# A change to a kernel

A Trainium2 kernel in raw Bass. Each change is traced through the code before it is run; then its result is given, and at the end why.

## The inputs

From the reference program:

~~~python
D_MODEL = 1024
BATCH = 1
SEQ = 256
DEPTH = 2
N_MIXERS = 2
N_ATTN_LAYERS = (DEPTH + 1) // 2
N_SSM_LAYERS = DEPTH // 2
HEAD_DIM = 64
N_HEADS = D_MODEL // (2 * HEAD_DIM)
Q_BLOCK = 128
REL_BUCKETS = 32
REL_MAX_DIST = 128
GROUP_CH = 16
GROUPS = D_MODEL // GROUP_CH
SSM_STATE = 64
SSM_CHUNK = 128
D_FF = 2816
FFN_RESIDUAL = 0.5
PLE_DIM = 256
N_NORMS = 8
RMS_EPS = 1e-6
NEG_INF = -1e30
DEPTH_2 = 1
N_Q_HEADS = 8
N_KV_HEADS = 2
WINDOW = 128
ATT_BLOCK = 128
N_BUCKETS = 32
MAX_DISTANCE = 128
REC_HEADS = 4
REC_KEY_DIM = 128
REC_VAL_DIM = 128
REC_CHUNK = 64
EPS = 1e-6
ATT_Q_W = N_Q_HEADS * HEAD_DIM
ATT_KV_W = N_KV_HEADS * HEAD_DIM
REC_K_W = REC_HEADS * REC_KEY_DIM
REC_V_W = REC_HEADS * REC_VAL_DIM
IN_W = ATT_Q_W + 2 * ATT_KV_W + 2 * REC_K_W + 2 * REC_V_W + 2 * D_MODEL
_drawn_inputs = setup_inputs
def setup_inputs(seed=0):
    out = dict(first_inputs(seed))
    for name, value in second_inputs(seed + 1).items():
        if name != "x":
            out[name + "_2"] = value
    return out
def setup_inputs(seed=0):
    import zlib
    import numpy as np
    out = dict(_drawn_inputs(seed))
    spreads = {}
    factors = {'ssm_lam_re': 64.0,
     'ssm_b_re': 2.856,
     'ssm_b_im': 2.865,
     'ssm_c_re': 2.846,
     'ssm_c_im': 2.875,
     'ssm_b_glu': 8.0,
     'rel_bias_2': 3.139,
     'norm_ffn1_2': 6.564,
     'norm_mix_2': 4.636,
     'attn_sinks_2': 64.0,
     'rec_norm_2': 34.198,
     'norm_ffn2_2': 6.859,
     'norm_ple_2': 64.0,
     'w_ple_gate_2': 2.921}
    for name, (base, spread) in spreads.items():
        noise = np.random.default_rng([zlib.crc32(name.encode()), seed]).standard_normal(out[name].shape)
        drawn = base * np.exp(spread * noise) if base else spread * noise
        out[name] = __import__('jax').numpy.asarray(drawn.astype(out[name].dtype))
    for name, factor in factors.items():
        out[name] = (out[name] * factor).astype(out[name].dtype)
    return out
~~~

## The kernel

This version passes the check below. Parts that the changes do not touch are left out, as marked.

~~~python
import math
from contextlib import ExitStack
import numpy as np
import concourse.bass as bass
from concourse import mybir
D = 1024
S = 256
FF = 2816
NF = FF // 128
U = 2048
HU = U // 2
NRAW = 2
NSPLIT = 4
# ... lines 14 to 22 left out
ATTN_AT, PLE_AT, GLU_AT, MIX_AT = 66, (164, 322, 518), 240, 398
# ... lines 24 to 31 left out
PLACED, STORED = 5, 12
# ... lines 33 to 37 left out
LINEARS = ("ffn0", "v0", "v2", "v3", "wo", "ffn1", "proj0", "gate0", "ffn2", "glu1", "glu2", "ffn3", "proj1", "gate1", "ffn4",
           "w_out", "ffn5", "proj2", "gate2")
BEFORE = ("", "ffn0", "wo", "ffn1", "gate0", "ffn2", "glu2", "ffn3", "gate1", "ffn4", "w_out", "ffn5", "gate2")
# ... lines 41 to 43 left out
LO, HI = slice(0, 512), slice(512, D)
def up_at(n, j):
    return FFN_AT[n] + (4 + 6 * (j - 1) if j else 0)
def down_at(n, f):
# ... lines 48 to 54 stand in the diff
SCORE_AT = [j + 2 for j in QK_AT]
def up_bank(n, j):
    return (0, 4)[min(j, 1)] if n != 1 else (4, 6)[min(j, 1)]
def turn_bank(n):
# ... lines 59 to 73 left out
def counts(per):
# ... lines 75 to 77 left out
    return lambda k, h, i=None: base[k] + h * per[k] + (per[k] if i is None else i + 1)
N_SQ1 = [2 * (k in POST) for k in range(N_SET)]
n_sq_first = counts([n + 2 for n in N_SQ1])
def n_sq(k, h, i=None):
# ... lines 82 to 84 left out
    i = n + 1 if i is None else i
    return n_sq_first(k, 0, 0) + (h * n + i if i < n else n + 2 * h + i)
n_yg = counts(N_SQ1)
n_x = counts([0] + [2] * 12)
# ... lines 89 to 91 left out
n_tr = counts([1 if k == PLACED else 0 if k == STORED else 2 for k in range(N_SET)])
n_part = counts([2 * (k in GATED) for k in range(N_SET)])
n_ev = counts([0 if k in (PLACED, STORED) else 2 for k in range(N_SET)])
# ... lines 95 to 97 left out
    def wait_ge(self, s, n):
        if self.seen.get(id(s), 0) < n:
            self.seen[id(s)] = n
            self.e.wait_ge(s, n)
class Weave:
# ... lines 103 to 106 left out
    def fill(self, n=1):
        while n and self.tasks:
            t = self.tasks.pop(0)
            if next(t, t) is not t:
# ... lines 111 to 120 left out
class Ahead:
    def __init__(self):
        self.n, self.done = 0, -1
    def upto(self, v):
        while self.n <= min(v + AHEAD, N_HALF - 1) and (self.n < NSPLIT or self.n - NSPLIT <= self.done):
            self.n += 1
            yield self.n - 1
def program(nc, w, rows, cols, pT, b1c, ssm_s, ssm_b, ssm_c, ssm_cc, oh, idn, eo, x, out, scr):
# ... lines 129 to 132 left out
    with ctx:
# ... lines 134 to 138 left out
        whi = sb("whi", [128, NSPLIT, HU], f32r)
        wlo = sb("wlo", [128, NSPLIT, HU], f32r)
        X = sb("X", [128, 2, D])
        xn = sb("xn", [128, 2, D])
# ... lines 143 to 150 left out
        gr = sb("gr", [128, 2, D])
# ... lines 152 to 161 left out
        PS = ctx.enter_context(nc.psum_tensor("PS", [128, 8, 512], f32))
# ... lines 163 to 182 left out
        def groups(kts, head, tail):
            g = [list(range(head))] + [[k] for k in range(head, kts - tail)] + [list(range(kts - tail, kts))]
# ... lines 185 to 199 left out
        s_hi, s_lo, s_used, s_y, s_half = (sem(n) for n in ("s_hi", "s_lo", "s_used", "s_y", "s_half"))
        s_gu, s_silu, s_hm, s_hT, s_hhi, s_hlo = (sem(n) for n in ("s_gu", "s_silu", "s_hm", "s_hT", "s_hhi", "s_hlo"))
        s_sq, s_yg, s_ms, s_r1, s_X, s_r2, s_xn = (sem(n) for n in ("s_sq", "s_yg", "s_ms", "s_r1", "s_X", "s_r2", "s_xn"))
# ... lines 203 to 213 left out
        s_perm, s_u, s_tg, s_in, s_st, s_ys, s_gelu, s_ghi, s_glo, s_z1, s_z2 = (
            sem(n) for n in ("s_perm", "s_u", "s_tg", "s_in", "s_st", "s_ys", "s_gelu", "s_ghi", "s_glo",
# ... lines 216 to 298 left out
        z1 = cut(2 * D).rearrange("p (h n) -> p h n", h=2)
# ... lines 300 to 349 left out
        M_PAIR = MIX_AT + 38
        PROJECTED = ((1, 0), (1, 2), (1, 4), (0, 0), (0, 2), (0, 4), (1, 6), (0, 6))
        M_OUT = MIX_AT + 46
        def m_half(j):
            return MIX_AT + 18 + 2 * (j + (j > 4) + (j > 6) + (j == 4) + (j == 6))
        def take_turns(k, steps, hooks={}):
            at = [0, 0]
            for i, h in enumerate(ORDER_DEFER if k in DEFER else ORDER):
# ... lines 358 to 362 left out
        def parts_of(u):
            n = HU // len(G_COLS[u])
            return [(slice(n * i, n * i + n), c) for i, c in enumerate(G_COLS[u])]
        def y_ready(q, k, h, low=False):
            name = BEFORE[k]
            if low:
                q.wait_ge(s_half, 2 * [n for n in LINEARS if n[0] != "v"].index(name) + h + 1)
            elif h:
                q.wait_ge(s_used, LAST[name] + 1)
            else:
                q.wait_ge(s_y, LINEARS.index(name) + 1)
        def sync(sp):
            q = Waits(sp)
            at = [1]
            def weights(v):
                while at[0] <= min((v + AHEAD - 1) // 2 + NRAW, N_HALF // 2 - 1):
                    u = at[0]
                    at[0] += 1
                    if u >= NRAW:
                        q.wait_ge(s_lo, 2 * (u - NRAW) + 1)
                        q.wait_ge(s_lo0, 2)
                    sp.dma_start(raw[:, u % NRAW, :], w[u]).then_inc(s_raw[u % NRAW], 16)
            def row(i):
                sp.dma_start(gr[:, i % 2, :], rows[i:i + 1, :].to_broadcast([128, D])).then_inc(s_row[i % 2], 16)
            def settle_rows(k):
                if k:
                    weights(LAST[BEFORE[k]] - 1)
# ... lines 390 to 395 left out
            def bias_in(k):
                if k:
                    q.wait_ge(s_X, n_x(8, 1))
                sp.dma_start(b_tab[0:32, 0:b_nh[k]], b_src[k]).then_inc(l_tab[k], 16)
                sp.dma_start(b_oh[0:32, :], oh).then_inc(l_tab[k], 16)
            def bias_out(k):
                weights(up_at(4 * k, 1) + 3)
                q.wait_ge(s_vec, (2, 5)[k])
                sp.dma_start(scr[k, 0:b_nh[k], :], b_vec[0:b_nh[k], :]).then_inc(s_scr, 16)
                weights(up_at(4 * k, 2) + 2)
                q.wait_ge(s_scr, 16 * k + 16)
                for i, (a, o, n) in enumerate(((0, 0, 256), (256, 128, 128))):
                    src = bass.AP(tensor=scr.tensor, offset=scr.offset + k * 16 * 384 + o, ap=[[1, 128], [384, b_nh[k]], [1, n]])
                    sp.dma_start(big[k][:, :, a:a + n], src).then_inc(l_big[k], 16)
            def ple_in(layer):
                q.wait_ge(s_X, n_x((2, 6, 10)[layer], 1))
# ... lines 412 to 416 left out
            weights(-AHEAD - 1)
            weights(0)
# ... lines 419 to 425 left out
            for i, d in enumerate((z_lre, z_lim, z_ldt, dsk)):
# ... lines 427 to 430 left out
            weights(up_at(1, 0))
            for i, d in enumerate(s_b):
# ... lines 433 to 435 left out
            weights(up_at(2, 0))
            q.wait_ge(s_sq, n_sq(4, 1))
            for i, d in enumerate(c0):
                sp.dma_start(d, ssm_c[i]).then_inc(l_bc, 16)
            weights(LAST["ffn2"] - 1)
# ... lines 441 to 447 stand in the diff
            q.wait_ge(s_z2, 4)
            row(ROW_GLU[1] + 2)
            settle_rows(6)
            ple_in(1)
# ... lines 452 to 459 left out
            weights(N_HALF)
            for h in range(2):
                for i, f in enumerate((LO, HI)):
# ... lines 463 to 465 left out
        def gpsimd(g):
# ... lines 467 to 479 left out
            def post_r(k, h):
                if k in POST:
                    if k == PLACED:
# ... lines 483 to 496 left out
            def link(i, done=s_gc):
                if done is s_gc:
# ... lines 499 to 502 left out
            def clear():
                q.wait_ge(s_X, n_x(2, 1))
# ... lines 505 to 564 left out
            q.wait_ge(s_X, n_x(9, 1))
# ... lines 566 to 570 left out
        def scalar(a):
            q = Waits(a)
            bg, ahead = Weave(), Ahead()
            def use(v):
                for u in ahead.upto(v):
                    if u:
                        q.wait_ge(s_raw[u // 2 % NRAW], 16 * (u // 2 // NRAW + 1))
                    else:
                        q.wait_ge(s_first, 16)
                    if u >= NSPLIT:
                        q.wait_ge(s_used, u - NSPLIT + 1)
                    hi, src = whi[:, u % NSPLIT, :], raw[:, u // 2 % NRAW, u % 2 * HU:u % 2 * HU + HU]
                    if u not in G_COLS:
                        a.activation(hi, src, ACT.Copy).then_inc(s_hi, 1)
                        continue
                    q.wait_ge(l_ct, 16)
                    for f, c in parts_of(u):
                        e = a.activation(hi[:, f], src[:, f], ACT.Copy, scale=ct[:, c:c + 1])
                        if u == 0:
                            e.then_inc(s_hi0, 1)
                    if u:
                        e.then_inc(s_hi, 1)
            def half_unit(v, n=1):
                use(v)
                ahead.done = v
                bg.fill(n)
            def linear(name, kts, head=1, tail=1, finish=None, there=None, n_fill=1):
                v0 = LAST[name] - kts + 1
                for ks in groups(kts, head, tail):
                    for k in ks:
                        use(v0 + k)
                        if there:
                            there(k)
                    if finish and ks[0] == 0:
                        finish()
                    ahead.done = v0 + ks[-1]
                    bg.fill(n_fill)
# ... lines 608 to 628 left out
            def load_table(f):
                q.wait_ge(s_mh, 1)
                a.activation(warm, mh[:, 0:1], f)
            def load_sigmoid(k):
                if k == 5:
                    load_table(ACT.Sigmoid)
            def squares2(k, h):
# ... lines 636 to 638 left out
                for i, f in enumerate((LO, HI)):
                    if k:
                        q.wait_ge(s_X, n_x(k, h, i))
# ... lines 642 to 685 left out
            def ffn(n):
                k = 2 * n
                def silu(j, h):
# ... lines 689 to 691 left out
                    if h:
                        q.wait_ge(s_used, up_at(n, j) + 4)
# ... lines 694 to 698 left out
                def hidden_hi(j):
                    J = NJ * n + j
                    q.wait_ge(s_hT, J + 1)
                    if j >= 2:
                        q.wait_ge(s_used, down_at(n, 2 * j - 3) + 1)
# ... lines 704 to 724 left out
                use(down_at(n, NF - 2))
                use(down_at(n, NF - 1))
# ... lines 727 to 730 left out
            def ple(layer):
                k = (3, 7, 11)[layer]
                v0 = LAST[f"proj{layer}"] - 1
                def projected(h):
                    if h:
                        q.wait_ge(s_used, LAST[f"proj{layer}"] + 1)
# ... lines 737 to 745 left out
                use(v0)
# ... lines 747 to 749 left out
                use(v0 + 1)
                projected(1)
                ahead.done = v0 + 1
                linear(f"gate{layer}", 8, head=2, tail=2, finish=rest, there=load_sigmoid)
            def exponential(h):
# ... lines 755 to 759 left out
                for m in range(2):
                    for c, (l, z) in enumerate(RNG):
# ... lines 762 to 778 left out
            def query_key(h):
                b = 4 + h % 2
                q.wait_ge(s_used, ATTN_AT + QK_AT[h] + 2)
                a.activation(turned(q_t[:, h, :]), in128(PS[:, b, 0:S]), ACT.Copy, scale=0.125)
                a.activation(k_t[:, h, :], PS[:, b, S:2 * S], ACT.Copy).then_inc(s_qk, 1)
            def values(name, bank, cols, out):
                for h in range(2):
                    if h:
                        q.wait_ge(s_used, LAST[name] + 1)
# ... lines 788 to 790 left out
            def attention():
# ... lines 792 to 802 left out
                linear("v0", 4, head=4, tail=0, finish=lambda: evict_hi(1, 1))
                use(ATTN_AT + 4)
                values("v0", 0, slice(0, 512), slice(0, 512))
                for j in range(4, 30):
                    if j == 18:
                        values("v2", 2, slice(0, 256), slice(512, 768))
                    if j == 24:
                        values("v3", 2, slice(256, 512), slice(768, 1024))
                    heads(j)
                    half_unit(ATTN_AT + j)
# ... lines 813 to 815 left out
                for j in (30, 31):
                    use(ATTN_AT + j)
                ahead.done = ATTN_AT + 31
# ... lines 819 to 862 left out
            def s5():
                use(GLU_AT)
                for m in range(2):
                    q.wait_ge(s_sc, 2 * m)
                    q.wait_ge(s_rho, 1)
                    r = rho[:, 16 * m:16 * m + 16][:, :, None]
                    if m == 0:
# ... lines 870 to 875 stand in the diff
                        q.wait_ge(s_ys, 2 * m + g + 1)
                        d = gelu[m][:, 512 * g:512 * g + 512].rearrange("p (v q c) -> p q v c", v=T, q=4)
                        y = PS[:, 4 * m + g, :].rearrange("p (q v c) -> p q v c", v=T, q=4)
                        a.activation(d, y, ACT.Gelu_apprx_tanh).then_inc(s_gelu, 1)
                    for g in range(2):
                        q.wait_ge(s_tg, 2 * m + g + 1)
# ... lines 882 to 889 stand in the diff
                    half_unit(v0[0])
                    half_unit(v0[0] + 1)
                    v0[0] += 2
                    return v0[0]
# ... lines 894 to 955 left out
                def sliding():
                    for j in range(4):
# ... lines 958 to 965 left out
                        for i in range(2):
                            for c, (l, z) in enumerate(RNG):
# ... lines 968 to 986 left out
                for j in range(2):
                    q.wait_ge(s_used, pair())
                    a.activation(fq[:, 2 * j:2 * j + 2, :], two(pair_bank(n)), ACT.Sigmoid).then_inc(m_sf, 1)
                    n += 1
                for j in range(2):
                    q.wait_ge(s_used, pair())
# ... lines 993 to 996 left out
                for j in range(2):
                    q.wait_ge(s_used, pair())
# ... lines 999 to 1001 left out
                q.wait_ge(s_used, v0[0] + 1)
# ... lines 1003 to 1005 left out
                q.wait_ge(s_used, v0[0] + 2)
# ... lines 1007 to 1013 left out
                q.wait_ge(s_used, v0[0])
# ... lines 1015 to 1017 left out
                for j in range(8):
                    while j < 2 and "d" not in done:
                        bg.fill()
                    if j in (4, 6):
                        q.wait_ge(s_used, pair())
# ... lines 1023 to 1027 left out
                    q.wait_ge(s_used, pair())
# ... lines 1029 to 1046 left out
                q.wait_ge(s_used, v0[0])
# ... lines 1048 to 1080 left out
        def vector(v):
# ... lines 1082 to 1084 left out
            def use(u0):
                for u in ahead.upto(u0):
                    if u:
                        q.wait_ge(s_hi, u)
                    hi = whi[:, u % NSPLIT, :]
                    src = raw[:, u // 2 % NRAW, u % 2 * HU:u % 2 * HU + HU]
                    lo = wlo[:, u % NSPLIT, :]
                    if u not in G_COLS:
                        v.tensor_tensor(lo, src, hi.bitcast(f32), SUB).then_inc(s_lo, 1)
                        continue
                    q.wait_ge(l_ct, 16)
                    for n, (f, c) in enumerate(parts_of(u)):
                        if u == 0:
                            q.wait_ge(s_hi0, n + 1)
                        e = v.scalar_tensor_tensor(lo[:, f], src[:, f], ct[:, c:c + 1], hi[:, f].bitcast(f32), MUL, SUB)
                        if u == 0:
                            e.then_inc(s_lo0, 1)
                    if u:
                        e.then_inc(s_lo, 1)
# ... lines 1104 to 1107 left out
            def linear(name, kts, head=1, tail=1, finish=None, there=None, n_fill=1):
                v0 = LAST[name] - kts + 1
                for ks in groups(kts, head, tail):
                    for k in ks:
                        use(v0 + k)
                        if there:
                            there(k)
                    if finish and ks[0] == 0:
                        finish()
                    ahead.done = v0 + ks[-1]
                    bg.fill(n_fill)
# ... lines 1119 to 1154 left out
            def add_x(k, h):
# ... lines 1156 to 1159 left out
                else:
                    q.wait_ge(s_X, n_x(k - 1, h))
# ... lines 1162 to 1167 left out
                for i, f in enumerate((LO, HI)):
# ... lines 1169 to 1172 left out
                    v.scalar_tensor_tensor(X[:, h, f], src[:, f], by, X[:, h, f], MUL, ADD).then_inc(s_X, 1)
# ... lines 1174 to 1326 left out
            def head_lo(h):
                hi, lo = o_place[h]
                q.wait_ge(a_oh, h + 1)
                v.tensor_tensor(lo, PS[:, o_bank(h), 0:S], hi.bitcast(f32), SUB).then_inc(a_ol, 1)
            def attention():
# ... lines 1332 to 1342 left out
                linear("v0", 4, head=4, tail=0, finish=lambda: evict_lo(1, 1))
                for j in range(4, 30):
                    heads(j)
                    half_unit(ATTN_AT + j)
# ... lines 1347 to 1357 left out
                for j in (30, 31):
                    use(ATTN_AT + j)
                ahead.done = ATTN_AT + 31
# ... lines 1361 to 1478 left out
            def s5():
                q.wait_ge(s_rot, 1)
                def low(m):
                    for g in range(2):
# ... lines 1483 to 1489 stand in the diff
                    xi = PS[:, 4 * m:4 * m + 4, :].rearrange("p b (i k n) -> p (b i) k n", i=4, k=2)[:, :, :, 0:NCH - 1]
                    co, si = (rot[:, c, i16, :][:, :, None, :].to_broadcast([128, 16, 2, NCH]) for c in range(2))
                    link(v.memset(t[:, :, :, 0:1], 0.0))
                    for z, n, zb in ((0, 4, None), (4, 4, 0), (8, 4, 8), (12, 4, 12)) if m == 0 else ((0, 8, 0), (8, 8, 8)):
# ... lines 1494 to 1497 left out
                        if zb is not None:
                            link(v.tensor_tensor(b[:, zb:z + n, :, f], xi[:, zb:z + n], si[:, zb:z + n, :, f], MUL), s_xr)
                    after_own()
                    q.wait_ge(s_xr, (3, 5)[m])
                    link(v.tensor_tensor(t[:, :, 0, f], t[:, :, 0, f], b[:, :, 1, f], ADD))
# ... lines 1503 to 1508 stand in the diff
                        flat_ = [a.rearrange("p i n -> p (i n)") for a in (turn_b[m][:, k], decay, chunk[m][:, k])]
                        v.tensor_tensor_scan(*flat_, 0.0, MUL, ADD).then_inc(s_sc, 1)
                    q.wait_ge(s_sc, 2 * m + 2)
# ... lines 1512 to 1517 left out
                    for z in (slice(0, 8), slice(8, 16)):
                        link(v.tensor_tensor(t[:, z], b[:, z], co[:, z], MUL))
                        after_own()
                        link(v.tensor_tensor(b[:, z], b[:, z], si[:, z], MUL))
# ... lines 1522 to 1528 stand in the diff
                        q.wait_ge(s_used, LAST["glu1"] + 1)
# ... lines 1530 to 1536 stand in the diff
                        y_ready(q, 6, h, i == 0)
                        v.tensor_tensor(xn[:, h, f], PS[:, 4 * h + i, :], g[:, f], ADD).then_inc(s_z2, 1)
            def mixers():
                v0, done = [MIX_AT], set()
# ... lines 1541 to 1662 left out
                def sliding():
                    for j in range(4):
# ... lines 1665 to 1673 left out
                        for c, (l, z) in enumerate(RNG):
# ... lines 1675 to 1689 left out
                        for c, (l, z) in enumerate(RNG):
# ... lines 1691 to 1750 left out
                for i in range(8):
# ... lines 1752 to 1759 left out
                    for j in () if m else (j0, j0 + 1):
                        q.wait_ge(s_used, v0[0])
# ... lines 1762 to 1769 left out
                linear("w_out", 8, tail=2)
# ... lines 1771 to 1808 left out
        def tensor(pe):
            q = Waits(pe)
            bg = Weave()
            def mm(o, l, r, start, stop):
                return pe.matmul(o, l, r, start=start, stop=stop)
            def mm_add(o, l, r):
                return pe.matmul(o, l, r, start=False, stop=True, skip_group_check=True)
            def weight(u):
                if u:
                    q.wait_ge(s_lo, u)
                else:
                    q.wait_ge(s_lo0, 2)
                return whi[:, u % NSPLIT, :], wlo[:, u % NSPLIT, :]
            def run(parts, base, last, by_half=None, finish=None, step=2, between=None):
                for h in range(2):
                    if between and h:
                        between()
                    if last:
                        for c in range(2):
                            for u, ahi, alo, first, end in parts:
                                hi, lo = weight(u)
                                l_hi, l_lo = ahi[:, 128 * h:128 * h + 128], alo[:, 128 * h:128 * h + 128]
                                for i, (l, r) in enumerate(((l_hi, hi), (l_hi, lo), (l_lo, hi))):
                                    e = mm(PS[:, base + step * h + c, :], l, r[:, 512 * c:512 * c + 512], first and i == 0, end and i == 2)
                                if h and c:
                                    e.then_inc(s_used, 1)
                                elif end:
                                    e.then_inc((s_y if c else s_half), 1)
                        continue
                    if by_half is not None:
                        q.wait_ge(s_xhi, n_ev(by_half, h, 0))
                        if h:
                            q.wait_ge(s_xlo, n_ev(by_half, h, 0))
                    for low in (False, True) if by_half is not None and not h else (None,):
                        if low:
                            if finish:
                                finish()
                            q.wait_ge(s_xlo, n_ev(by_half, h, 0))
                        for u, ahi, alo, first, end in parts:
                            hi, lo = weight(u)
                            l_hi, l_lo = ahi[:, 128 * h:128 * h + 128], alo[:, 128 * h:128 * h + 128]
                            for i, (l, r) in enumerate(((l_hi, hi), (l_hi, lo), (l_lo, hi))):
                                if low is None or low == (i == 2):
                                    for c in range(2):
                                        e = mm(PS[:, base + step * h + c, :], l, r[:, 512 * c:512 * c + 512], first and i == 0, end and i == 2)
                            if low is False:
                                continue
                            if h:
                                e.then_inc(s_used, 1)
            def linear(name, acts, base=0, head=1, tail=1, by_half=None, finish=None, ready=None, n_fill=1, step=2, between=None, after=None):
                kts = len(acts)
                v0 = LAST[name] - kts + 1
                for ks in groups(kts, head, tail):
                    parts = []
                    for k in ks:
                        if len(ks) == 1:
                            weight(v0 + k)
                        parts.append((v0 + k, *acts[k], k == 0, k == kts - 1))
                        if ready:
                            ready(k)
                    first = by_half is not None and ks[0] == 0
                    run(parts, base, ks[-1] == kts - 1, by_half if first else None, finish if first else None, step, None if ks[0] else between)
                    if first:
                        q.wait_ge(s_xlo, n_ev(by_half, 1))
                    bg.fill(n_fill)
                    if after:
                        after(ks[-1])
            def half_unit(u, o):
                hi, lo = (a.rearrange("p (k n) -> p k n", k=8) for a in weight(u))
                for k in range(8):
                    mm(o, hi[:, k, :], xhi[:, k, :], k == 0, False)
                    mm(o, hi[:, k, :], xlo[:, k, :], False, False)
                    e = mm(o, lo[:, k, :], xhi[:, k, :], False, k == 7)
                e.then_inc(s_used, 1)
            def first_half_unit(u, o, settled):
                hi, lo = (a.rearrange("p (k n) -> p k n", k=8) for a in weight(u))
                for k in range(8):
                    q.wait_ge(s_xhi, n_ev(settled, 1, k // 4))
                    mm(o, hi[:, k, :], xhi[:, k, :], k == 0, False)
                    mm(o, lo[:, k, :], xhi[:, k, :], False, False)
                for k in range(8):
                    q.wait_ge(s_xlo, n_ev(settled, 1, k // 4))
                    e = mm(o, hi[:, k, :], xlo[:, k, :], False, k == 7)
                e.then_inc(s_used, 1)
            x_acts = [(xhi[:, k, :], xlo[:, k, :]) for k in range(8)]
            p_acts = [(phi[:, k, :], plo[:, k, :]) for k in range(2)]
            def fill_in(b, u, n):
                hi, _ = weight(u)
                for _ in range(n):
                    mm(PS[:, b, :], hi[:, 0:128], hi[:, 0:512], True, True)
            def turn_idle(k, b, s, n, products=4):
                q.wait_ge(s, n)
                fill_in(b, LAST[BEFORE[k]] + 1, products)
            def meanwhile(k, h):
                b = tr_bank(k, h, 0)
                if h and k not in DEFER:
                    if k == PLACED:
                        return
                    fill_in(b, LAST[BEFORE[k]] + 1, 4)
                    return
# ... lines 1909 to 1917 stand in the diff
                q.wait_ge(l_id, 16)
                if k not in FOLDED and not (h and k in DEFER):
                    meanwhile(k, h)
                if k == PLACED:
# ... lines 1922 to 1932 left out
                for kq in range(2):
                    if k == 0:
                        q.wait_ge(l_x[h], 16)
                    elif k in FOLDED:
                        q.wait_ge(s_X, n_x(k, h, kq))
# ... lines 1938 to 1948 left out
            def start(n):
                k = 2 * n
                if k in GATED:
                    b = tr_bank(k, 0, 0)
                    q.wait_ge(s_gate, n_part(k, 0, 1))
                    turn_idle(k, b, s_sq, n_sq(k, 0, 1), 3)
                    turn_idle(k, b, s_r1, n_r1(k, 0), 3)
                transposed(k, 0)
            def ffn(n):
                k = 2 * n
                def up(j):
                    v0, b = up_at(n, j), up_bank(n, j)
                    for tiles in tiles_of(n, j):
                        pairs = [tiles[i:i + 2] for i in range(0, len(tiles), 2)]
                        for h in range(2):
# ... lines 1964 to 1968 left out
                            if n == 0 and j == 0 and h == 0 and tiles == (0,):
                                hi, lo = (a[:, 0, :].rearrange("p (k n) -> p k n", k=2) for a in (whi, wlo))
                                q.wait_ge(s_xlo, n_ev(k, 0, 0))
                                for z in range(2):
                                    q.wait_ge(s_hi0, z + 1)
                                    mm(o, xhi[:, z, 0:128], hi[:, z, :], z == 0, False)
                                    mm(o, xlo[:, z, 0:128], hi[:, z, :], False, False)
                                for z in range(2):
                                    q.wait_ge(s_lo0, z + 1)
                                    mm(o, xhi[:, z, 0:128], lo[:, z, :], False, False)
                                continue
                            for pair in pairs:
                                for low in (False, True):
                                    for i in pair:
                                        if j == 0 and h == 0 and tiles == (0, 1) and i == 1 and not low:
                                            transposed(k, 1)
                                        if j == 0:
                                            q.wait_ge(s_xlo if low else s_xhi, n_ev(k, h, i // 2))
                                        hi, lo = (a.rearrange("p (k n) -> p k n", k=2) for a in weight(v0 + i))
                                        for z in range(2):
                                            kt = 2 * i + z
                                            l_hi, l_lo = (a[:, kt, 128 * h:128 * h + 128] for a in (xhi, xlo))
                                            if low:
                                                e = mm(o, l_lo, hi[:, z, :], False, kt == 7)
                                            else:
                                                mm(o, l_hi, hi[:, z, :], kt == 0, False)
                                                mm(o, l_hi, lo[:, z, :], False, False)
                                        if low and h:
                                            e.then_inc(s_used, 1)
                                            bg.fill()
                                        elif low and i == 3:
# ... lines 2000 to 2012 left out
                def part(f):
                    q.wait_ge(s_hlo, NJ * n + f // 2 + 1)
                    return down_at(n, f), hhi[:, f % 4, :], hlo[:, f % 4, :], f == 0, f == NF - 1
                up(0)
                for j in range(1, NJ):
                    up(j)
                    for f in (2 * j - 2, 2 * j - 1):
                        weight(down_at(n, f))
                        run([part(f)], 0, False)
# ... lines 2022 to 2024 left out
                run([part(NF - 2), part(NF - 1)], 0, True)
            def ple(layer):
                k = (3, 7, 11)[layer]
                v0 = LAST[f"proj{layer}"] - 1
                q.wait_ge(s_plo, layer + 1)
                for i in range(2):
                    if i:
                        transposed(k, 0)
                    hi, lo = weight(v0 + i)
                    for h in range(2):
                        l_hi, l_lo = (a[:, 128 * h:128 * h + 128] for a in p_acts[i])
                        for c in range(2):
                            f = slice(512 * c, 512 * c + 512)
                            for z, (l, r) in enumerate(((l_hi, hi), (l_hi, lo), (l_lo, hi))):
                                e = mm(PS[:, 4 + 2 * h + c, :], l, r[:, f], i == 0 and z == 0, i == 1 and z == 2)
                            if h and c:
                                e.then_inc(s_used, 1)
# ... lines 2042 to 2044 left out
                linear(f"gate{layer}", x_acts, 4, head=2, tail=2, by_half=k, finish=lambda: transposed(k, 1),
# ... lines 2046 to 2083 left out
            def attention():
                def values(name, cols, bank, ns, last, by_half=None):
                    w_n = cols.stop - cols.start
                    per = HU // w_n
                    for h in range(2):
                        for low, n in [(b, n) for b in (False, True) for n in ns] if by_half is not None and not h else [(None, n) for n in ns]:
                            if low is not True and by_half is not None:
                                q.wait_ge(s_xhi, n_ev(by_half, h, n // 2))
                            if low is not False and by_half is not None:
                                q.wait_ge(s_xlo, n_ev(by_half, h, n // 2))
                            if low is False and h == 0 and n == 2:
                                transposed(1, 1)
                            u = LAST[name] - 8 // per + 1 + n
                            hi, lo = (a.rearrange("p (k n) -> p k n", k=per) for a in weight(u))
                            for k in range(per):
                                kt = per * n + k
                                l_hi, l_lo = (a[:, 128 * h:128 * h + 128] for a in x_acts[kt])
                                for i, (l, r) in enumerate(((l_hi, hi), (l_hi, lo), (l_lo, hi))):
                                    if low is None or low == (i == 2):
                                        e = mm(PS[:, bank + h, cols], l, r[:, k, :], kt + i == 0, kt == 7 and i == 2)
                            if low is False:
                                continue
                            if h:
                                e.then_inc(s_used, 1)
# ... lines 2108 to 2119 left out
                for h in range(8):
                    if h == 6:
                        for n in range(2):
                            values("v2", slice(0, 256), 2, (n,), n == 1)
# ... lines 2124 to 2127 left out
                    for n in range(2):
                        half_unit(ATTN_AT + QK_AT[h] + n, PS[:, b, S * n:S * n + S])
                        heads(QK_AT[h] + n)
                for n in range(2):
                    values("v3", slice(256, 512), 2, (n,), n == 1)
                    heads(22 + n)
                q.wait_ge(s_qk, 8)
                linear("wo", o_place, 4, tail=2, step=-2, ready=lambda k: q.wait_ge(a_ol, k + 1),
                       between=lambda: q.wait_ge(s_vv, 6), after=lambda k: heads(24 + k))
# ... lines 2137 to 2168 left out
            def s5():
                for n in (1, 2):
                    q.wait_ge(s_u, n)
                    fill_in(0, GLU_AT, 3)
# ... lines 2173 to 2193 left out
                def from_states(m, half=None):
                    whole, turned_ = chunk[m], turn_b[m]
                    if m == 0:
                        terms = ((1, 0, whole[:, 0]), (1, 1, whole[:, 1]), (2, 1, turned_[:, 0]), (3, 0, turned_[:, 1]))
                    else:
                        terms = ((4 + 2 * half, 0, whole[:, 0]), (5 + 2 * half, 1, whole[:, 1]))
                    for ready, k, state in terms:
                        q.wait_ge(s_st, ready)
                        for i in range(8 * half, 8 * half + 8) if m else range(16):
                            e = mm_add(yb(m, i), state[:, i, :], cst[:, k, 16 * m + i, :, :].rearrange("p v n -> p (v n)"))
                            if i % 8 == 7 and ready == terms[-1][0]:
                                e.then_inc(s_ys, 1)
                def gelu_turned(m, g):
                    q.wait_ge(s_gelu, 2 * m + g + 1)
# ... lines 2208 to 2226 stand in the diff
                    n -= 2
                    if n >= 0:
                        s, c = ((m_sf, n + 1) if n < 2 else (m_q, n - 1) if n < 4 else (m_aq, n - 3) if n < 6 else
                                (m_ak, 1) if n == 6 else (m_av, 1) if n == 7 else None) if n < 8 else (
# ... lines 2231 to 2395 left out
                hi, lo = weight(u0[0] + 1)
                for h in range(2):
                    o = PS[:, 4 + nb[0] % 2, 128 * h:128 * h + 128]
                    for k in range(8):
                        f = slice(128 * k, 128 * k + 128)
                        l_hi, l_lo = (z[:, k, 128 * h:128 * h + 128] for z in (xhi, xlo))
                        mm(o, l_hi, hi[:, f], k == 0, False)
                        mm(o, l_hi, lo[:, f], False, False)
                        e = mm(o, l_lo, hi[:, f], False, k == 7)
                e.then_inc(s_used, 1)
# ... lines 2406 to 2408 left out
                for c in range(4):
                    hi, lo = weight(u0[0])
                    u0[0] += 1
                    for k in range(2):
                        kt = 2 * c + k
                        f = slice(512 * k, 512 * k + 512)
                        for h in range(2):
                            l_hi, l_lo = (z[:, kt, 128 * h:128 * h + 128] for z in (xhi, xlo))
                            mm(PS[:, h, :], l_hi, hi[:, f], kt == 0, False)
                            mm(PS[:, h, :], l_hi, lo[:, f], False, False)
                            e = mm(PS[:, h, :], l_lo, hi[:, f], False, kt == 7)
                    e.then_inc(s_used, 1)
# ... lines 2421 to 2435 left out
                def projected(i, ks):
                    m, j0 = PROJECTED[i]
                    hi, lo = (z.rearrange("p (j k n) -> p j k n", j=2, k=4) for z in weight(u0[0] + i))
                    for j in (j0, j0 + 1):
# ... lines 2440 to 2442 left out
                        for k in ks:
                            ahi, alo = r_place[k] if m else (hhi[:, k, :], hlo[:, k, :])
                            mm(o, hi[:, j - j0, k, :], ahi, k == 0, False)
                            mm(o, hi[:, j - j0, k, :], alo, False, False)
                            e = mm(o, lo[:, j - j0, k, :], ahi, False, k == 3)
                    if 3 in ks:
                        e.then_inc(s_used, 1)
                for n, ks in enumerate(((0, 1), (2, 3))):
# ... lines 2451 to 2461 left out
                linear("w_out", m_place, 0, tail=2, ready=lambda k: q.wait_ge(m_plo, k + 1))
# ... lines 2463 to 2501 left out
def pack(i):
# ... lines 2503 to 2505 left out
    def rows_(m, n=1024):
        per = U // n
        k = m.reshape(-1, per, 128, n)
        for j in range(k.shape[0]):
            units.append(k[j].transpose(1, 0, 2).reshape(128, U))
    def ffn(w_in, w_out):
        down = w_out.reshape(NF // 2, 256, D)
        for j in range(NF // 2):
            rows_(np.concatenate([w_in[:, 256 * j:256 * j + 256], w_in[:, FF + 256 * j:FF + 256 * j + 256]], 1), 512)
            if j:
                rows_(down[j - 1])
        rows_(down[NF // 2 - 1])
    for l in range(2):
        ffn(i["ffn_w_in"][l, 0], i["ffn_w_out"][l, 0])
        if l == 0:
            qkv = i["attn_w_qkv"][0]
            rows_(qkv[:, 2048:2560], 512)
            for h in range(8):
                if h == 6:
                    rows_(qkv[:, 2560:2816], 256)
                ws(qkv[:, 128 * h:128 * h + 128], qkv[:, D + 128 * h:D + 128 * h + 128])
            rows_(qkv[:, 2816:3072], 256)
# ... lines 2528 to 2535 stand in the diff
    ffn(i["w_ffn1_in_2"][0], i["w_ffn1_out_2"][0])
    w = i["w_in_2"][0]
    aq, ak, av, rq, rf, ri, rg, ga, gb = np.split(w, np.cumsum([512, 128, 128, 512, 512, 512, 512, 1024]), axis=1)
# ... lines 2539 to 2546 left out
    rows_(ri, 512)
# ... lines 2548 to 2551 left out
    wa = i["w_att_proj_2"][0].reshape(8, 64, D)
# ... lines 2553 to 2558 left out
    rows_(i["w_out_2"][0])
    ffn(i["w_ffn2_in_2"][0], i["w_ffn2_out_2"][0])
    rows_(i["w_ple_proj_2"][0])
    rows_(i["w_ple_gate_2"][0])
# ... lines 2563 to 2569 left out
def layout(i):
# ... lines 2571 to 2573 left out
    rows = [g[0, j] for j in (1, 2, 3, 5, 7)] + [g[1, 1], g[1, 2], i["ssm_b_glu"][0, :D], i["ssm_b_glu"][0, D:]]
# ... lines 2575 to 2582 left out
    for n, m in enumerate(folded):
# ... lines 2584 to 2614 left out
def kernel(**inputs):
# ... lines 2616 to 2620 left out
    out = nc.dram_tensor("out_0", (1, S, D), mybir.dt.float32, kind="ExternalOutput").ap()
# ... lines 2622 to 2626 left out
~~~

## The check

Each version is built for the chip and then run in the instruction-level simulator with its race detector on. The run must end, and the outputs must be finite and agree with the reference within bounds. A version can fail by a data race, a semaphore race, a deadlock, NaN or inf, wrong values, a read of memory that it has not written, or a refusal by the build. The simulator fills memory that was never written with NaN and refuses most reads of bytes that still belong to an earlier tile.

## Change 1, to the kernel above

~~~diff
--- before.py
+++ after.py
@@ -48,7 +48,7 @@
     j = f // 2
     return FFN_AT[n] + (8 + 6 * j if j < NJ - 1 else 64) + f % 2
 LAST = {f"ffn{n}": down_at(n, NF - 1) for n in range(6)}
-LAST.update(v0=ATTN_AT + 3, v2=ATTN_AT + 17, v3=ATTN_AT + 23, wo=ATTN_AT + 31, glu1=GLU_AT + 7, glu2=GLU_AT + 15, w_out=MIX_AT + 53)
+LAST.update(v0=ATTN_AT + 3, v2=ATTN_AT + 17, v3=ATTN_AT + 23, wo=ATTN_AT + 31, glu1=GLU_AT + 11, glu2=GLU_AT + 15, w_out=MIX_AT + 53)
 LAST.update({f"proj{i}": PLE_AT[i] + 1 for i in range(3)})
 LAST.update({f"gate{i}": PLE_AT[i] + 9 for i in range(3)})
 QK_AT = [(4 if h < 6 else 6) + 2 * h for h in range(8)]
@@ -441,7 +441,7 @@
             q.wait_ge(s_ys, 2)
             for i in ROW_GLU:
                 row(i)
-            weights(LAST["glu1"])
+            weights(LAST["glu1"] - 2)
             q.wait_ge(s_z1, 2)
             row(ROW_GLU[0] + 2)
             weights(LAST["glu2"] - 1)
@@ -870,6 +870,7 @@
                         q.wait_ge(s_sq, n_sq(PLACED, 1))
                         a.activation(decay[:, :, 0:1], r, ACT.Copy, scale=0.0)
                     a.activation(decay[:, :, 1:NCH], r.to_broadcast([128, 16, NCH - 1]), ACT.Copy).then_inc(s_dec, 1)
+                load_table(ACT.Gelu_apprx_tanh)
                 def gelu_high(m):
                     q.wait_ge(s_in, 8)
                     for g in range(2):
@@ -882,8 +883,8 @@
                         y = PS[:, 4 * m + g, :].rearrange("p (v e n) -> p v e n", v=T, e=2)
                         a.activation(in_time(xhi, m, g), y, ACT.Copy).then_inc(s_ghi, 1)
                 gelu_high(0)
-                linear("glu1", 8, there=lambda k: gelu_high(1) if k == 4 else None)
-                linear("glu2", 8, tail=2, there=load_sigmoid)
+                linear("glu1", 12, there=lambda k: gelu_high(1) if k == 4 else None)
+                linear("glu2", 4, tail=2, there=lambda k: load_sigmoid(k + 4))
             def mixers():
                 v0, done = [MIX_AT], set()
                 def pair():
@@ -1483,7 +1484,6 @@
                         q.wait_ge(s_ghi, 2 * m + g + 1)
                         y = PS[:, 4 * m + g, :].rearrange("p (v e n) -> p v e n", v=T, e=2)
                         v.tensor_tensor(in_time(xlo, m, g), y, in_time(xhi, m, g).bitcast(f32), SUB).then_inc(s_glo, 1)
-                use(GLU_AT)
                 for m in range(2):
                     t, b = (a.rearrange("p k i n -> p i k n") for a in (chunk[m], turn_b[m]))
                     f, i16 = slice(1, NCH), slice(16 * m, 16 * m + 16)
@@ -1503,6 +1503,7 @@
                     link(v.tensor_tensor(t[:, :, 1, f], t[:, :, 1, f], b[:, :, 0, f], SUB))
                     if m:
                         low(0)
+                        use(GLU_AT)
                     after_own()
                     q.wait_ge(s_dec, m + 1)
                     for k in range(2):
@@ -1522,7 +1523,7 @@
                         after_own()
                         v.tensor_tensor(t[:, z, 0, :], t[:, z, 0, :], b[:, z, 1, :], SUB).then_inc(s_st, 1)
                         v.tensor_tensor(t[:, z, 1, :], t[:, z, 1, :], b[:, z, 0, :], ADD).then_inc(s_st, 1)
-                linear("glu1", 8, there=lambda k: low(1) if k == 4 else None)
+                linear("glu1", 12, there=lambda k: low(1) if k == 4 else None)
                 g = row_in(ROW_GLU[0])
                 for h in range(2):
                     if h:
@@ -1530,7 +1531,7 @@
                     else:
                         q.wait_ge(s_y, LINEARS.index("glu1") + 1)
                     v.tensor_tensor(z1[:, h, :], flat(4 * h + 2), g, ADD).then_inc(s_z1, 1)
-                linear("glu2", 8, tail=2)
+                linear("glu2", 4, tail=2)
                 g = row_in(ROW_GLU[1])
                 for h in range(2):
                     for i, f in enumerate((LO, HI)):
@@ -1909,9 +1910,9 @@
                 if k in POST:
                     turn_idle(k, b, s_sq, n_sq(k, h, 0))
                     turn_idle(k, b, s_r1, n_r1(k, h))
-                turn_idle(k, b, s_X, n_x(k, h, 1))
+                turn_idle(k, b, s_X, n_x(k, h, 1), 9 if k == PLACED else 4)
                 if k not in DEFER:
-                    turn_idle(k, b, s_X, n_x(k, 1, 1))
+                    turn_idle(k, b, s_X, n_x(k, 1, 1), 8 if k == PLACED else 4)
             def transposed(k, h):
                 if k == STORED:
                     return
@@ -2208,19 +2209,48 @@
                     for n in range(T):
                         e = pe.transpose(PS[:, 4 * m + g, 128 * n:128 * n + 128], gelu[m][:, 512 * g + 128 * n:512 * g + 128 * n + 128], idt[:, :])
                     e.then_inc(s_tg, 1)
-                def second(k):
-                    if k == 3:
-                        for g in range(2):
-                            from_states(1, g)
-                        for g in range(2):
-                            gelu_turned(1, g)
+                u1 = [GLU_AT + k + k // 4 * 4 for k in range(8)]
+                u2 = [GLU_AT + 4 + k + k // 4 * 4 for k in range(8)]
+                def part(u, k):
+                    return u[k], *x_acts[k], k == 0, k == 7
+                def second_half(k, h, low):
+                    u, (ahi, alo) = u2[k], x_acts[k]
+                    q.wait_ge(s_hi, u)
+                    hi, lo = whi[:, u % NSPLIT, :], wlo[:, u % NSPLIT, :]
+                    if low is not False:
+                        weight(u)
+                    l_hi, l_lo = ahi[:, 128 * h:128 * h + 128], alo[:, 128 * h:128 * h + 128]
+                    for i, (l, r) in enumerate(((l_hi, hi), (l_lo, hi), (l_hi, lo))):
+                        if low is None or low == (i == 2):
+                            for c in range(2):
+                                e = mm(PS[:, 4 * h + c, :], l, r[:, 512 * c:512 * c + 512], k == 0 and i == 0, False)
+                    return e
                 own(0)
+                fill_in(2, GLU_AT, 5)
                 from_states(0)
                 for g in range(2):
                     gelu_turned(0, g)
                 own(1)
-                linear("glu1", x_acts, 2, step=4, ready=lambda k: q.wait_ge(s_glo, k // 2 + 1), after=second)
-                linear("glu2", x_acts, 0, tail=2, step=4)
+                for k in range(4):
+                    q.wait_ge(s_glo, k // 2 + 1)
+                    run([part(u1, k)], 2, False, step=4)
+                for k in range(2):
+                    second_half(k, 0, False)
+                for g in range(2):
+                    from_states(1, g)
+                for g in range(2):
+                    second_half(2 + g, 0, False)
+                    gelu_turned(1, g)
+                for k in range(4):
+                    second_half(k, 0, True)
+                q.wait_ge(s_glo, 4)
+                for k in range(4):
+                    second_half(k, 1, None).then_inc(s_used, 1)
+                for k in range(4, 8):
+                    run([part(u1, k)], 2, k == 7, step=4)
+                for k in (4, 5):
+                    run([part(u2, k)], 0, False, step=4)
+                run([part(u2, 6), part(u2, 7)], 0, True, step=4)
             def mixers():
                 u0, done, nb = [MIX_AT], set(), [0]
                 def bank_free(n):
@@ -2528,8 +2558,9 @@
             rows_(i["attn_w_o"][0])
         else:
             glu = i["ssm_w_glu"][0].reshape(4, 4, 2, 32, 2 * D).transpose(0, 2, 1, 3, 4).reshape(D, 2 * D)
-            rows_(glu[:, 0:D])
-            rows_(glu[:, D:])
+            for j in range(2):
+                rows_(glu[512 * j:512 * j + 512, 0:D])
+                rows_(glu[512 * j:512 * j + 512, D:])
         ffn(i["ffn_w_in"][l, 1], i["ffn_w_out"][l, 1])
         rows_(i["ple_w_proj"][l])
         rows_(i["ple_w_gate"][l])
~~~

### Trace

1. The diff in order:
   - `LAST["glu1"]` moves from GLU_AT+7 to +11.
   - Sync calls `weights(LAST["glu1"] - 2)`.
   - Scalar gains a Gelu table load, and its linears become 12 and 4 long.
   - Vector moves `use(GLU_AT)` behind `low(0)` at m=1; its linears also become 12 and 4.
   - Tensor raises the fill counts for PLACED, adds `fill_in(2, GLU_AT, 5)` in bank 2, and replaces the two linears with explicit `run` and `second_half` calls on banks 0-7, using s_hi, s_lo, s_glo and s_used.
   - `pack` interleaves the glu halves.

2. Unit numbers. GLU_AT is 240. `u1` gives 240-243 and 248-251. `u2` gives 244-247 and 252-255. In `pack`, 512 rows by 1024 columns make two raw units of 2048, that is four half units, in the order value, gate, value, gate. This matches both lists. `linear("glu1", 12)` starts at 251-11=240 and `linear("glu2", 4)` at 255-3=252. The counts agree.

3. s_used must be u+1 after unit u. `run` increments at h=1 for 240-243. `second_half(k, 1, None).then_inc(s_used, 1)` does so for 244-247. Units 248-250 use `run`; 251 uses the last form, one increment at `h and c`. Units 252-253 come singly and 254-255 in the last form. The sequence is complete and in order, so 251 gives 252, the value that Vector's h=1 z1 wait takes from `LAST["glu1"] + 1`. s_y and s_half rise once at k=7 of each half, before and after z1 as earlier.

4. Can the moved `use(GLU_AT)` starve the fills? `fill_in` calls `weight(240)`, needing s_lo 240. If that came only behind `low(0)`, a cycle would form through s_ghi, s_tg and `from_states(0)`. The tail of ffn2 calls use up to 239; the PE's last pair is 238-239. With done at 237 the bound is 241 for an AHEAD of 2 or more, and 240 for 1. Unit 240 is therefore split during ffn2 and the cycle does not form. Units 242-243 wait until after `low(0)`, and the PE reads those only in its glu1 runs, after s_glo 1 and 2. They need s_hi 243, which Scalar's opening `use(GLU_AT)` supplies after s_used 240.

5. Scalar at k=4 calls `use(244)` and then `gelu_high(1)`, which waits for s_tg 3 and 4. The PE runs `second_half(2)`, transposes g=0, runs `second_half(3)`, transposes g=1. These want s_hi 246 and 247. Done is 243, so the slot bound allows n up to 247; the other bound is 244+AHEAD. The definition of AHEAD is left out. Sync's expression `(v + AHEAD - 1) // 2 + NRAW` together with four slots is consistent with 3, and with 3 unit 247 is split before `gelu_high(1)`. Its s_used need is 244, given by unit 243, which needs s_glo 2 and s_lo 243 only. A smaller AHEAD would deadlock; nothing printed shows one.

6. Does the PE's reading of s_hi alone expose a low half? In `second_half`, products 0 and 1 use hi and product 2 uses lo. For low False, product 2 is skipped; for low True and None, `weight(u)` waits s_lo. Vector lows 244-247 come from its linear after the m=1 states. `from_states(1)` needs only those states, and `low(1)` needs s_ghi 3 and 4, which need no s_lo above 243. No loop.

7. Sync. `weights(238)` with AHEAD 3 reaches pair 122, needing s_lo 241. `weights(249)` reaches (249+2)//2+2=127, needing s_lo 251, which Vector gives inside glu1. Units before z1 reach at most 254, in pair 127. `weights(254)` reaches 130, needing 257; with done 253 Vector reaches it before glu2 ends. The row for z1 was issued earlier. This closes.

8. PSUM. glu1 uses banks 2,3 and 6,7; gate uses 0,1 and 4,5. `second_half(k, 0, False)` opens banks 0 and 1 at k=0. Their readers, `gelu_high(0)` and `low(0)`, ended by s_glo 2, awaited at u1 k=2. Banks 4,5 hold y and the turned gelu for m=1; gate h=1 starts after `q.wait_ge(s_glo, 4)`. The start flag stands once per bank, and later products carry False. The PSUM page of the Trainium skill says `first_mm` clears only its own bank, so other groups remain intact. Activations 0-3 are ready by s_glo 2 and 4-7 by s_glo 4.

9. `fill_in(2, GLU_AT, 5)` writes bank 2 between `own(0)` and `from_states(0)`. At m=0 Vector reads `PS[:, 0:4]`; z 8-11 is bank 2, finished at s_xr 2. Is that read ordered before the fill? The s_st wait comes after the fill, and s_lo 240 is older. The order rests on the wait inside `own(0)`, whose lines are left out. It needs s_xr 1 for its own banks 0,1; a wait of 3 would cover bank 2. This stays open. Bank 2 has no later reader before glu1 starts with first True.

10. Smaller items. The PLACED fills only repeat products under existing waits. `load_table` waits s_mh and writes a scratch cell on the same engine. `load_sigmoid(k + 4)` fires at k=1. The accumulation order changes only fp32 rounding.

11. The new order, counts and packing agree everywhere they can be followed. The riskiest access is the bank 2 fill, with the s_hi 247 dependence next; the latter is closed by the slot bound `self.n - NSPLIT <= self.done` under an AHEAD of 3. The printed lines establish no fault, so the forecast is a pass, with a race in bank 2 as the main alternative.

Verdict before the run: it passes the check (chance of passing: 73 in 100).

### Result

The version passed the check. It also gave the right result on a Trainium2 chip.

## Why change 1 passed

A near version deadlocked:

~~~text
DeadlockException: Deadlock detected!
simulate(): machine quiescent with 53 timeline(s) still parked — deadlock:
  core 0 I-11318: parked on SemWait { wait: SyncWait { sync_type: semaphore, id: 127, ant_name: Some("s_lo"), wait_mode: sem_ge_imm, wait_value: Some(254), wait_reg: None }, receive_overhead_ns: 29 }
  core 0 I-11336: 
~~~

From that version to this one:

~~~diff
--- before.py
+++ after.py
@@ -442,5 +442,5 @@
             for i in ROW_GLU:
                 row(i)
-            weights(LAST["glu1"] - 4)
+            weights(LAST["glu1"] - 2)
             q.wait_ge(s_z1, 2)
             row(ROW_GLU[0] + 2)
~~~

The weight feed holds, and it could most easily have broken before `z1`. Sync loads raw pairs, then blocks on `q.wait_ge(s_z1, 2)`. Vector writes `z1` only after `linear("glu1", 12, ...)`. Its last call is `use(251)` with `done` 250, so `self.n - NSPLIT <= self.done` allows unit 254, and `v + AHEAD` reaches 254 if AHEAD is 3. Unit 254 is in raw pair 127. `weights(LAST["glu1"] - 2)` is `weights(249)`, giving (249+2)//2+2 = 127, so that pair is requested before Sync blocks.

The near version calls `weights(247)`, giving (247+2)//2+2 = 126, whose last unit is 253. Scalar then cannot split 254, Vector waits for `s_hi` 254 before `z1`, and Sync waits for `z1`. The message's wait for `s_lo` at 254 is likely the tensor queue's `weight(254)` in the final `run([part(u2, 6), part(u2, 7)], 0, True, step=4)`, a victim of that cycle.

AHEAD's definition is left out, but the deadlock fits 3: 2 would stop `use(251)` at 253, and 4 would make the near call reach pair 127. The deciding rule comes from the code: every pair that the lookahead demands before `z1` must be requested before the wait on `s_z1`.

The trace in hindsight. Step 7 decided it: `weights(249)` reaches pair 127, and "Units before z1 reach at most 254, in pair 127". Recounted, both hold, as does the need for `s_lo` 251. One statement in step 3 is false: it says that `s_y` and `s_half` rise once. In the last form of `run`, `s_y` rises once per linear (h=0, c=1), but `s_half` rises twice (c=0 of each h), as `y_ready` expects; the verdict does not depend on it. Steps 4, 5 and 7 rested on an AHEAD that is left out; the near version's deadlock supports the 3 they inferred. Step 9 left the bank 2 fill open because the wait inside `own(0)` is left out; the pass shows that the simulator met no race there, and the chip gave the right result, but the ordering line stays unseen. Step 11 ranked that fill above the prefetch limit on which the near version failed.

To carry over. When a linear is lengthened or weight units are reordered in a kernel with lookahead, compute the highest unit that the last `use` before a consumer's signal demands, and check that the loading queue requests its raw pair before waiting on that signal.
